# A change to a kernel

A Trainium2 kernel in raw Bass. Each change is traced through the code before it is run; then its result is given, and at the end why.

## The inputs

From the reference program:

~~~python
D_MODEL = 1024
BATCH = 1
SEQ = 1024
DEPTH = 1
CTX_LEN = 256
GRID_W = 64
GLA_HEADS = 4
GLA_DK = 128
GLA_DV = 256
GLA_KW = GLA_HEADS * GLA_DK
GLA_VW = GLA_HEADS * GLA_DV
GATE_RANK = 16
GATE_NORM = 16.0
CHUNK = 64
ROPE_BASE = 10000.0
POOL_WINDOWS = (2, 4, 8, 16)
POOL_GROUPS = 4
POOL_W = D_MODEL
POOL_GW = POOL_W // POOL_GROUPS
EPS = 1e-6
IN_SPLITS = (GLA_KW, GLA_KW, GLA_VW, GLA_VW, GATE_RANK, GATE_RANK, POOL_W, POOL_W, D_MODEL, D_MODEL)
D_IN = 2 * GLA_KW + 2 * GLA_VW + 2 * GATE_RANK + 2 * POOL_W + 2 * D_MODEL
HEAD_DIM = 64
N_HEADS = D_MODEL // HEAD_DIM
N_FOX_HEADS = N_HEADS // 2
N_SB_HEADS = N_HEADS - N_FOX_HEADS
FOX_WIDTH = N_FOX_HEADS * HEAD_DIM
SB_WIDTH = N_SB_HEADS * HEAD_DIM
MIX_WIDTH = FOX_WIDTH + SB_WIDTH
IN_COLS = 3 * FOX_WIDTH + N_FOX_HEADS + 3 * SB_WIDTH
D_FF = ((8 * D_MODEL // 3 + 127) // 128) * 128
CONV_WIDTH = 3
BLOCK_Q = 128
_drawn_inputs = setup_inputs
def setup_inputs(seed=0):
    out = dict(first_inputs(seed))
    for name, value in second_inputs(seed + 1).items():
        if name != "x":
            out[name + "_2"] = value
    return out
def setup_inputs(seed=0):
    import zlib
    import numpy as np
    out = dict(_drawn_inputs(seed))
    spreads = {}
    factors = {'b_mod': 3.776, 'conv_b_2': 5.013}
    for name, (base, spread) in spreads.items():
        noise = np.random.default_rng([zlib.crc32(name.encode()), seed]).standard_normal(out[name].shape)
        drawn = base * np.exp(spread * noise) if base else spread * noise
        out[name] = __import__('jax').numpy.asarray(drawn.astype(out[name].dtype))
    for name, factor in factors.items():
        out[name] = (out[name] * factor).astype(out[name].dtype)
    return out
~~~

## The kernel

This version passes the check below. Parts that the changes do not touch are left out, as marked.

~~~python
import numpy as np
import concourse.bass as bass
from concourse import mybir
F32 = mybir.dt.float32
F32R = mybir.dt.float32r
BF16 = mybir.dt.bfloat16
U8 = mybir.dt.uint8
U16 = mybir.dt.uint16
ALU = mybir.AluOpType
ACT = mybir.ActivationFunctionType
AX = mybir.AxisListType
P = 128
D = 1024
KT = D // P
T = 1024
TT = T // P
TC = 256
NB = 512
EPS = 1e-6
HEADS, DK, DV = 4, 128, 256
RANK = 16
# ... lines 22 to 33 left out
HD = 64
# ... lines 35 to 39 left out
R0 = dict(c=0, cc=8, ng=16, bm=24, bgf=48, bgb=52, gg=56, ps=58, ag=66, fg=74, sg=78, fn=82, fin=90, f1=98)
# ... lines 41 to 46 left out
    jobs, ctx = [("ctx", n) for n in range(3)], 3
# ... lines 48 to 56 left out
PRE_JOBS = pre_jobs()
J_LR = len(PRE_JOBS)
J_GLA = J_LR + 1
# ... lines 60 to 69 left out
class Steps:
# ... lines 71 to 76 left out
    def mark(self, engine, name, ins):
        ins.then_inc(self.sems[engine], 1)
        self.n[engine] += 1
        key = (engine, name)
        assert key not in self.at, key
        self.at[key] = (self.n[engine], self.loop.get(engine))
        return ins
# ... lines 84 to 91 left out
        before, per = self.known.get(loop, (0, 1))
        return before + (n - before) + turn * per
    def wait(self, eng, engine, name, turn=None):
        eng.wait_ge(self.sems[engine], self.value(engine, name, turn))
    def wait_last(self, eng, engine, names, turn=None):
        self.wait(eng, engine, max(names, key=lambda name: self.value(engine, name, 0)), turn)
    def settle(self, engine, eng):
        eng.sem_inc(self.settled[engine], 1)
# ... lines 100 to 102 left out
        self.before = self.n[engine]
# ... lines 104 to 110 left out
def program(nc, a, out, known):
    base = (nc.sbuf_base + 511) // 512 * 512
    KB = 1024
    END = 229344 - base
    def sb(name, off, shape, dt=F32):
        return nc.alloc_sbuf_tensor_at(name, shape, dt, offset=base + off)[tuple(slice(None) for _ in shape)]
    H = [sb("H_hi", 0, [P, KT, T], F32R), sb("H_lo", 32 * KB, [P, KT, T], F32R)]
# ... lines 118 to 122 left out
    par = sb("par", C0, [P, R0_ROWS + R1_ROWS + R2_ROWS])
    ident = sb("ident", C0 + 1152, [P, P])
    ones = sb("ones", C0 + 1664, [P, P])
    lvl = sb("lvl", C0 + 2176, [P, len(LEVELS), P], U8)
    mod = sb("mod", C0 + 3072, [P, 24, 2])
    gsc = sb("gsc", C0 + 3264, [P, KT, 2])
# ... lines 129 to 131 left out
    epsc = sb("epsc", C0 + 4128, [P, 1])
# ... lines 133 to 139 left out
    G = [nc.alloc_psum_tensor(f"G{s}", [P, 2 * NB], F32)[:, :] for s in range(2)]
    S2 = nc.alloc_psum_tensor("S2", [P, 2 * NB], F32)[:, :]
    U2 = nc.alloc_psum_tensor("U2", [P, 2 * NB], F32)[:, :]
    U = [U2[:, 0:NB], U2[:, NB:2 * NB]]
    def scratch(name, shape):
        return nc.dram_tensor(name, shape, F32, kind="Internal").ap()
# ... lines 146 to 149 left out
    sem = nc.alloc_semaphore
    w_landed = [sem("w_landed0"), sem("w_landed1")]
    w_hi_made, w_ready, gemm_done = sem("w_hi_made"), sem("w_ready"), sem("gemm_done")
    S = Steps(known)
    S.start(nc, ("pe", "act", "dve", "pool"))
    engines = {"pe": nc.tensor, "act": nc.scalar, "dve": nc.vector, "pool": nc.gpsimd}
    def passes(slot, mov, tiles, dst, n_cols=T, late=None):
        return products((w_hi[:, slot], w_lo[:, slot]), mov, tiles, dst, n_cols, late)
    def products(weights, mov, tiles, dst, n_cols, late=None):
        (whi, wlo), (hi, lo) = weights, mov
# ... lines 160 to 169 left out
    def gemm(j, slot, mov, freed=None, n_cols=T, kt=KT, pair=None, late=None):
        pe = nc.tensor
        pe.wait_ge(w_ready, j + 1)
        if freed:
            S.wait(pe, *freed)
        passes(slot, mov, range(kt), G[slot] if pair is None else pair, n_cols, late).then_inc(gemm_done, 1)
    def load_w(j, slot, src, kt=KT, first=False):
        if not first:
            nc.sync.wait_ge(w_ready, j - 1)
        nc.sync.dma_start(w_raw[:, slot, 0:kt, :], src).then_inc(w_landed[slot], 16)
    def split_hi(eng, j, slot, landed, kt=KT, first=False):
        eng.wait_ge(w_landed[slot], 16 * (landed - J_GLA // 2))
        if not first:
            eng.wait_ge(gemm_done, j - 1)
        dst, src = w_hi[:, slot, 0:kt, :], w_raw[:, slot, 0:kt, :]
        i = eng.activation(dst, src, ACT.Copy) if eng is nc.scalar else \
# ... lines 186 to 192 stand in the diff
        split_hi(nc.gpsimd, j, slot, landed, kt)
        split_lo(j, slot, kt)
    def slab(w, j):
        return w[bass.ds(j, 1)].rearrange("j p k c -> p (j k) c")
    def settle(eng, turn=None):
        S.settle({nc.scalar: "act", nc.vector: "dve"}[eng], eng)
    def barrier(engine, n):
        eng = engines[engine]
        S.mark(engine, f"phase {n} ended", eng.drain())
        for other in ("pe", "act", "dve"):
            S.wait(eng, other, f"phase {n} ended")
    def after_phase(eng, n):
        for other in ("pe", "act", "dve"):
            S.wait(eng, other, f"phase {n} ended")
    w_in, w_mod = a["w_in"], a["w_mod"]
    o = W0
    def take(name, shape, dt=F32, size=None):
        nonlocal o
        n = int(np.prod(shape[1:])) * {F32: 4, F32R: 4, BF16: 2, U8: 1}[dt]
        step = 512 if n >= 4096 else 32
        at = o = (o + step - 1) // step * step
        o = (o + n + 31) // 32 * 32
        assert o <= END, (name, o, END)
        return sb(name, at, shape, dt)
    hc = [take("hc_hi", [P, KT, TC], F32R), take("hc_lo", [P, KT, TC], F32R)]
    c_at = o
    cT = take("cT", [P, KT, TC])
# ... lines 220 to 236 stand in the diff
    smask = take("smask", [P, T], BF16)
    kc = take("kc", [P, T])
    assert o <= c_at + 8 * KB
    wup = sb("wup", c_at + 8 * KB, [P, 2, HEADS * DK])
# ... lines 241 to 256 left out
    pw = take("pool_work", [P, 2, T])
    assert o <= fourth_at, (o, fourth_at)
    o = fourth_at + 8 * KB
    pz = take("silu_zB", [P, 2, T])
# ... lines 261 to 268 stand in the diff
    pre_w = [(w_hi[:, s, :, :], w_lo[:, s, :, :]) for s in range(2)] + [(w_third[0], w_third[1])]
    pre_w.append((sb("w_fourth_hi", fourth_at, [P, KT, P], F32R), sb("w_fourth_lo", fourth_at + 4 * KB, [P, KT, P], F32R)))
    pre_raw = [sb(f"pre_raw{s}", at, [P, KT, P]) for s, at in enumerate((80 * KB, 84 * KB, 68 * KB, fourth_at + 4 * KB))]
    SLOTS = len(pre_w)
    ALL_PRE = PRE_JOBS + [("lr", 0)]
    BIG = [j for j, (kind, n) in enumerate(PRE_JOBS) if kind in "uz"]
    def pre_src(kind, n):
        if kind == "p":
            return a["w_pool"][n], 2
        if kind in "uz":
            return w_in[W_GROUP + 4 * (n // 2) + n % 2 + (2 if kind == "z" else 0)], KT
        if kind == "lr" or n == 0:
            return w_in[W_LR], KT
        at = GLA_JOBS * (n - 1) if n < 5 else GLA_JOBS * ((n - 5) // 2) + 2 + (n - 5) % 2
        return w_in[W_HEAD + at], KT
    def pre_reader(kind, n):
        return "dve" if kind == "p" else "act", (kind, "job", n)
    def pre_load(j):
        src, kt = pre_src(*ALL_PRE[j])
# ... lines 288 to 300 stand in the diff
        if kind == "p":
            S.wait(pe, "dve", ("pooled lo", n // 2, 1))
        if j >= 2:
            S.wait(pe, *pre_reader(*ALL_PRE[j - 2]))
        mov = hc if kind == "ctx" else d_mov if kind == "p" else H
        products(pre_w[j % SLOTS], mov, range(pre_src(kind, n)[1]), G[j % 2], TC if kind == "ctx" else T).then_inc(gemm_done, 1)
    def broadcast(ap, n):
        return ap.to_broadcast([ap.shape[0], ap.shape[1], n])
    def chunks(v, n=8):
        return v.rearrange("p (c t) -> p c t", c=n)
    def chunk_mask(dst, name):
        g = nc.gpsimd
# ... lines 313 to 344 stand in the diff
            S.wait(sp, "pool", "gate weights cleared")
            sp.dma_start(wup[0:RANK, 0, :], a["w_gate_up_f"]).then_inc(cpar_landed, 16)
            sp.dma_start(wup[RANK:2 * RANK, 1, :], a["w_gate_up_b"]).then_inc(cpar_landed, 16)
            for j in range(3, J_LR + 1):
                if j == 3:
# ... lines 350 to 356 stand in the diff
                    S.wait(sp, "dve", ("pooled", n - 1))
# ... lines 358 to 370 stand in the diff
            pre_split(3)
            chunk_mask(smask, "chunk mask")
            for j in range(4, J_LR + 1):
# ... lines 374 to 433 stand in the diff
                    S.mark("pe", ("ctx gates", d, hh), mm)
            def turn_values(i):
                S.wait(pe, "act", ("ctx", "job", 6 + 2 * i))
                S.wait(pe, *(("act", ("ctx gates", 1, i)) if i < 2 else ("dve", ("vc", i - 2))))
# ... lines 438 to 441 left out
            def turn_keys(d):
                S.wait(pe, "dve", ("ctx keys", d))
                for h in range(2):
                    S.wait(pe, *(("dve", ("vc", 2 + h)) if d == 0 else ("act", ("ctx keys turned", 0, h))))
# ... lines 446 to 448 left out
            def updates(d):
                for h in range(HEADS):
                    S.wait(pe, "act", ("ctx keys turned", d, h // 2))
                    if d == 0 and h < 2:
                        S.wait(pe, "act", ("ctx keys turned", 1, h))
# ... lines 454 to 458 left out
            for j in range(3, J_LR):
# ... lines 460 to 467 left out
                elif b in (14, 15):
                    updates(b - 14)
            S.mark("pe", "phase 2 ended", pe.drain())
            pre_gemm(J_LR)
            after_phase(pe, 2)
# ... lines 473 to 485 stand in the diff
                    S.wait(act, "dve", "ctx squares added")
# ... lines 487 to 510 stand in the diff
                src = G[j % 2]
                if kind == "ctx":
                    src = src[:, 0:TC]
                    if n == 0:
                        src, dst = src[0:2 * RANK], lrc[0:2 * RANK]
                        S.wait(act, "pool", "ctx low rank cleared")
                    elif n < 5:
                        dst = kc[:, (n - 1) * TC:n * TC]
                    else:
                        i = n - 5
                        if i >= 4:
                            S.wait(act, "pe", ("vc turned", i // 2 - 2))
                        dst = vcT[:, (i // 2) % 2, i % 2, :]
                    i = act.activation(dst, src, ACT.Copy)
                elif kind == "u":
                    S.wait(act, "dve", ("pooled", n - 1) if n else "pool pads")
                    i = act.activation(u_in[:, 0:T], src, ACT.Copy)
                else:
                    if n >= 2:
# ... lines 530 to 549 stand in the diff
                    S.wait(act, "pe", ("ctx gates", d, hh))
                    for h in range(2):
                        head = 2 * hh + h
                        i = act.activation(c_g[d][:, d + head * TC:d + (head + 1) * TC], U[hh][:, h * TC:(h + 1) * TC],
                                           ACT.Identity, bias=col("bgb" if d else "bgf", head))
                    S.mark("act", ("ctx gates", d, hh), i)
            def gate_logs():
                S.wait(act, "act", ("ctx gates", 1, 1))
# ... lines 558 to 560 left out
                S.wait(act, "act", "ctx gates abs")
# ... lines 562 to 564 left out
                S.wait(act, "act", "ctx gates exp")
                for d in range(2):
                    S.mark("act", ("ctx gate logs", d), act.activation(c_l[d], c_l[d], ACT.Ln, bias=1.0))
            def keys_turned(d):
                for h in range(2):
# ... lines 570 to 575 stand in the diff
                    act.dma_start(b_d[n], pz[:, n % 2, :]).then_inc(b_stored, 16)
                else:
                    evac(j)
                b = BIG.index(j) if j in BIG else None
# ... lines 580 to 593 left out
            act.wait_ge(s0_stored, 16)
            barrier("act", 2)
        @block.vector
        def _(v):
# ... lines 598 to 657 stand in the diff
                for d in range(2):
                    S.wait(v, "act", ("ctx gate logs", d))
                    S.mark("dve", ("ctx logs", d), v.scalar_tensor_tensor(c_g[d][:, d:d + T], c_g[d][:, d:d + T], 0.0, c_l[d], ALU.min, ALU.subtract))
                S.wait(v, "dve", ("ctx logs", 1))
                S.mark("dve", "ctx last logs", v.tensor_copy(c_t[:, 1, :].unsqueeze(2), chunks(c_g[1][:, 1:T + 1])[:, :, CH - 1:CH]))
# ... lines 663 to 672 left out
            def copy_values(i):
                S.wait(v, "pe", ("vc turned", i))
# ... lines 675 to 686 left out
            def pool_windows(t):
# ... lines 688 to 691 left out
                do(("pool windows", t), v.tensor_tensor(w, cs[:, PAD + half:PAD + half + T], cs[:, PAD - half:PAD - half + T], ALU.subtract))
                v.wait_ge(inv_landed, 16 * (g + 1))
                do(("pool means", t), v.tensor_tensor(w, w, inv, ALU.mult))
                do(("pooled", t), v.tensor_tensor(w, w, u_in[:, 0:T], ALU.subtract))
            def pooled_parts(g):
# ... lines 697 to 702 stand in the diff
                kind, n = PRE_JOBS[j]
                if kind == "u":
                    pool_windows(n)
                    if n == 1:
# ... lines 707 to 734 left out
        raw, sw = take("raw", [P, T]), take("swapped", [P, T])
        L = [take("sums_f", [P, T + 8]), take("sums_b", [P, T + 8])]
        vT = take("vT", [P, T])
        V = take("V", [P, TT, DV])
        E = [take("exps0", [P, T]), take("exps1", [P, T])]
# ... lines 740 to 746 left out
        tab_landed, wup_landed, s_landed, swapped = sem("tables_landed"), sem("wup_landed"), sem("states_landed"), sem("swap_landed")
        gate_stored, a_stored = sem("gates_stored"), sem("a_stored")
        PAIRS = len(LEVELS) + 2
# ... lines 750 to 758 left out
        def _(sp):
# ... lines 760 to 767 left out
            S.wait(sp, "pool", "head gate weights cleared")
            for h in range(HEADS):
                if h:
                    S.wait(sp, "pe", "gates b1", h - 1)
# ... lines 772 to 782 left out
        def _(g):
# ... lines 784 to 793 left out
        def _(pe):
            S.enter("pe", "gla")
            with pe.Fori(0, HEADS) as h:
# ... lines 797 to 819 left out
                for d in range(2):
                    if d:
                        job(1)
                    for n in range(2):
                        S.wait(pe, "act", *((f"gates f{n}", h) if d else (f"summed r{n}", h - 1)))
# ... lines 825 to 887 left out
        def _(act):
# ... lines 889 to 892 left out
            with act.Fori(0, HEADS) as h:
# ... lines 894 to 896 left out
                def swap(turn):
                    for q in range(4):
                        src = q ^ 1
# ... lines 900 to 944 left out
                def exps(w):
                    for e in range(2):
# ... lines 947 to 950 left out
                        src = L[0][:, 0:T] if w == PAIRS - 1 and e == 0 else E[e]
# ... lines 952 to 955 left out
                def gate(i):
# ... lines 957 to 994 left out
        def _(v):
            def do(name, ins):
                return S.mark("dve", name, ins)
# ... lines 998 to 1001 left out
            with v.Fori(0, HEADS) as h:
# ... lines 1003 to 1040 left out
                def exponents(w):
# ... lines 1042 to 1046 left out
                    _, kl, kr = block_view(E[0], s)
                    _, ql, qr = block_view(E[1], s)
# ... lines 1049 to 1053 left out
                def place(w):
# ... lines 1055 to 1114 left out
        def load_pair(j0, w, i, kt=KT):
            for m in range(2):
                load_w(j0 + 2 * i + m, (j0 + m) % 2, slab(w, 2 * i + m), kt)
        def loads_of_8(j0, w, kt=KT, first=0):
            with nc.sync.Fori(first, KT // 2) as i:
                load_pair(j0, w, i, kt)
        def split_pair(j0, i, kt=KT):
# ... lines 1122 to 1126 left out
        def products_of_8(name, j0, mov, kt=KT, late=None, freed=None):
# ... lines 1128 to 1175 left out
        def _(sp):
# ... lines 1177 to 1183 left out
        def _(g):
# ... lines 1185 to 1194 left out
        def _(pe):
# ... lines 1196 to 1203 left out
        def _(act):
# ... lines 1205 to 1241 left out
        def _(v):
            def do(name, ins):
                S.mark("dve", name, ins)
                return name
# ... lines 1246 to 1298 left out
        ON = take("att_out", [P, TT, P])
# ... lines 1300 to 1320 left out
        TILES = [(hh, tt) for hh in range(2) for tt in range(TT)]
# ... lines 1322 to 1335 left out
        def _(sp):
# ... lines 1337 to 1347 left out
        def _(g):
            split(J_FL, J_FL % 2, J_FL // 2 + 1)
            def add_squares(x, i, name):
                for n in range(2):
                    S.wait(g, "act", f"{x} squares {n}", i)
                s = SQ["fs".index(x)]
                S.mark("pool", name, g.tensor_tensor(s, s, osq, ALU.add))
# ... lines 1355 to 1377 left out
        def _(pe):
# ... lines 1379 to 1388 left out
            def scores(i, x, n):
                hh, tt = TILES[n]
# ... lines 1391 to 1404 left out
            def turned(i, x, n):
                maker, made = ("act", f"f probs {n}") if x == "f" else ("dve", f"s probs {n}")
# ... lines 1407 to 1418 left out
            def values(i, x, n):
                hh, tt = TILES[n]
# ... lines 1421 to 1475 left out
        def _(act):
# ... lines 1477 to 1493 left out
            with act.Fori(0, HEADS) as i:
# ... lines 1495 to 1502 left out
                def chain(x, n):
                    hh, tt = TILES[n]
                    w = (tt + 1) * P
                    if x == "f":
                        S.wait(act, "dve", f"f scores {n}", i)
                        S.mark("act", f"f probs {n}", act.activation(pr[n % 2][:, 0:w], pr[n % 2][:, 0:w], ACT.Exp, scale=-1.0,
                                                                     bias=mn[:, n % 2, :], accum_out=rs[:, n % 4, :]))
# ... lines 1510 to 1571 left out
        def _(v):
            def do(name, ins):
                S.mark("dve", name, ins)
                return name
# ... lines 1576 to 1596 left out
            with v.Fori(0, HEADS) as i:
                def me(name):
                    S.wait(v, "dve", name, i)
                def chain(x, n):
                    hh, tt = TILES[n]
# ... lines 1602 to 1623 left out
                def out_of(x, n):
                    hh, tt = TILES[n]
                    src, dst = G[0][:, (n % 2) * NB + HD * hh:(n % 2) * NB + HD * hh + HD], ON[:, tt, HD * hh:HD * hh + HD]
# ... lines 1627 to 1641 left out
                def low_parts(x, m):
                    for hh in range(2):
                        own, other = slice(HD * hh, HD * hh + HD), slice(HD - HD * hh, P - HD * hh)
                        S.wait(v, "act", f"{x} {'qk'[m]} high {hh}", i)
                        high = (Qh, Ks)[m][hh][own, :].bitcast(F32)
# ... lines 1647 to 1725 left out
        def _(sp):
# ... lines 1727 to 1738 left out
        def _(g_):
# ... lines 1740 to 1743 left out
        def _(pe):
# ... lines 1745 to 1764 left out
            for t in range(TT):
                for h in range(2):
                    if t:
                        S.wait(pe, ("act", "dve")[h], f"staged {t - 1}")
                    for b in range(4):
                        k = 4 * h + b
                        if (t, k) == (0, 0):
                            S.wait(pe, "dve", "down2 scaled 0", KT // 2 - 1)
                        if (t, k) == (0, KT - 1):
                            S.wait(pe, "dve", "down2 scaled 1", KT // 2 - 1)
# ... lines 1775 to 1782 left out
        def _(act):
            S.wait(act, "pe", "out2 summed")
            S.mark("act", "out2 root", act.activation(bs[:, 1, :], S2, ACT.Sqrt, scale=1.0 / D, bias=epsc))
            for g, f0, nf, up, down in ffn_jobs():
# ... lines 1787 to 1789 left out
                with act.Fori(0, nf) as f:
                    for m in range(2):
                        S.wait(act, "dve", f"up{g} normed {m}", f)
# ... lines 1793 to 1809 left out
            S.wait(act, "pe", "down2 summed")
            S.mark("act", "down2 root", act.activation(rN, G[0][:, 0:TT], ACT.Sqrt, scale=1.0 / D, bias=epsc))
            S.wait(act, "dve", "down2 rstd")
            for t in range(TT):
                S.wait(act, "pe", f"out turned {t} 0")
# ... lines 1815 to 1818 left out
        def _(v):
            def do(name, ins):
                S.mark("dve", name, ins)
                return name
            S.wait(v, "act", "out2 root")
            do("out2 rstd", v.reciprocal(bs[:, 1, :], bs[:, 1, :]))
            S.wait(v, "dve", "out2 rstd")
            for g, f0, nf, up, down in ffn_jobs():
                S.enter("dve", f"up{g}")
                with v.Fori(0, nf) as f:
# ... lines 1829 to 1841 left out
                    S.wait(v, "act", f"up{g} silu", f)
                    S.wait(v, "dve", f"up{g} conv 1", f)
                    do(f"up{g} act", v.tensor_tensor(tile2(A[1], f).bitcast(F32), gs[:, 0, :], gs[:, 1, :], ALU.mult))
                    S.wait(v, "act", f"up{g} hi", f)
# ... lines 1846 to 1851 left out
                with v.Fori(0, KT // 2) as i:
                    for m in range(2):
# ... lines 1854 to 1856 left out
                        if last:
                            S.wait(v, "act", f"down2 square {m}", i)
                            do(f"down2 sum {m}", v.tensor_tensor(S2, S2, bs[:, m, :], ALU.add))
                            do(f"down2 scaled {m}", v.tensor_scalar(tile2(X2, k), tile2(X2, k), par[:, bass.ds(k + R0["fin"], 1)], None, ALU.mult))
                            S.wait(v, "dve", f"down2 scaled {m}", i)
                S.leave("dve", KT // 2)
            do("down2 squares", v.tensor_copy(bs[:, 0, :], S2))
            S.wait(v, "act", "down2 root")
            do("down2 rstd", v.reciprocal(rN, rN))
            S.wait(v, "dve", "down2 rstd")
            for t in range(TT):
                S.wait(v, "pe", f"out turned {t} 1")
# ... lines 1869 to 1872 left out
        def _(act):
# ... lines 1874 to 1878 left out
def layout(inputs):
    one = {n: np.asarray(v) for n, v in inputs.items()}
    one |= {n: v[0] for n, v in one.items() if n not in ("c_ctx", "final_norm_g", "final_norm_g_2")}
    rows = [one[n].reshape(-1, P) for n in ("c", "c_ctx", "norm_g", "b_mod", "b_gate_f", "b_gate_b", "gla_norm_g", "pool_scale",
                                            "attn_norm_g_2", "fox_out_g_2", "sb_out_g_2", "ffn_norm_g_2", "final_norm_g_2", "final_norm_g",
                                            "conv_b_2")] + [one["conv_w_2"].reshape(-1, P)]
    eight = range(0, D, P)
    return {
# ... lines 1887 to 1893 stand in the diff
        "w_gate_up_b": one["w_gate_up_b"],
        "w_branch_a": slabs(one["w_branch_a"], eight),
        "w_branch_b": slabs(one["w_branch_b"], eight),
        "w_out": slabs(one["w_out"], eight),
        "w_in_2": slabs(one["w_in_2"], ATT_COLS),
# ... lines 1899 to 1927 left out
def kernel(**inputs):
# ... lines 1929 to 1936 left out
    _, steps = write_down({})
    nc, _ = write_down(steps)
    return run(nc, [arrays], core_ids=[0]).results[0]["out"]
~~~

## The check

Each version is built for the chip and then run in the instruction-level simulator with its race detector on. The run must end, and the outputs must be finite and agree with the reference within bounds. A version can fail by a data race, a semaphore race, a deadlock, NaN or inf, wrong values, a read of memory that it has not written, or a refusal by the build. The simulator fills memory that was never written with NaN and refuses most reads of bytes that still belong to an earlier tile.

## Change 1, to the kernel above

~~~diff
--- before.py
+++ after.py
@@ -186,7 +186,7 @@
             eng.tensor_tensor(dst, src, ones.unsqueeze(1).to_broadcast([P, kt, P]), ALU.mult)
         i.then_inc(w_hi_made, 1)
     def split_lo(j, slot, kt=KT):
-        nc.gpsimd.wait_ge(w_hi_made, j + 1)
+        nc.gpsimd.wait_ge(w_hi_made, j + 1 - J_GLA)
         nc.gpsimd.tensor_tensor(w_lo[:, slot, 0:kt, :], w_raw[:, slot, 0:kt, :],
                                 w_hi[:, slot, 0:kt, :].bitcast(F32), ALU.subtract).then_inc(w_ready, 1)
     def split(j, slot, landed, kt=KT):
@@ -220,17 +220,16 @@
     acc = take("squares_added", [P, T])
     s_at = o
     sq = take("sq", [P, 2, T])
-    silp = take("silu_c", [P, KT, P])
-    mrow = [take("modulation_rows0", [P, NB]), take("modulation_rows1", [P, NB])]
     diag = take("rstd_diagonals", [P, TT, P])
     xT = take("xT", [P, KT, T])
-    wm = [sb(f"wm{q}", 16 * KB * q, [P, KT, NB]) for q in range(4)]
-    wm5 = take("wm5", [P, KT, NB])
+    o += 8 * KB
+    wm = [sb(f"wm{q}", 16 * KB * q, [P, 4, KT, P]) for q in range(4)]
+    wm5 = take("wm5", [P, 4, KT, P])
     fourth_at = o
-    wm += [take("wm4", [P, KT, NB]), wm5]
+    wm += [take("wm4", [P, 4, KT, P]), wm5]
     kept_at = o
     rbc = take("ctx_rstd", [P, TC])
-    modr = take("modulation_columns", [P, 24, 2])
+    silp = take("silu_c", [P, KT, 2])
     rstd = take("x_rstd", [P, TT])
     o = c_at
     lrc = take("lrc", [P, TC])
@@ -261,8 +260,7 @@
     assert o <= kept_at, (o, kept_at)
     c_kn = [sb("c_kfT", W0, [P, 8, P]), sb("c_kbT", W0 + 4 * KB, [P, 8, P])]
     par_landed, ident_landed, const_landed = sem("params_landed"), sem("identity_landed"), sem("constants_landed")
-    ctx_landed, x_landed, wm_landed = sem("ctx_landed"), [sem(f"x_landed{k}") for k in range(KT)], [sem(f"wm_landed{q}") for q in range(6)]
-    first_landed = [sem(f"wm0_landed{i}") for i in range(4)]
+    ctx_landed, x_landed, wm_landed = sem("ctx_landed"), [sem(f"x_landed{k}") for k in range(KT)], [[sem(f"wm_landed{q}_{i}") for i in range(4)] for q in range(6)]
     s0_stored, cpar_landed = sem("s0_stored"), sem("ctx_params_landed")
     inv_landed, b_stored = sem("inv_landed"), sem("b_stored")
     pre_landed = [sem(f"pre_landed{s}") for s in range(4)]
@@ -288,13 +286,24 @@
         if j >= SLOTS:
             nc.sync.wait_ge(gemm_done, j - SLOTS + 1)
         nc.sync.dma_start(pre_raw[j % SLOTS][:, 0:kt, :], src).then_inc(pre_landed[j % SLOTS], 16)
+    HI_ON_ACT = [j for j, (kind, n) in enumerate(PRE_JOBS) if j >= 3 and (kind == "ctx" or j in (3, 5))]
+    def pre_hi(eng, j):
+        kt = pre_src(*ALL_PRE[j])[1]
+        hi, raw = pre_w[j % SLOTS][0][:, 0:kt, :], pre_raw[j % SLOTS][:, 0:kt, :]
+        eng.wait_ge(pre_landed[j % SLOTS], 16 * (j // SLOTS + 1))
+        if eng is nc.scalar:
+            S.mark("act", ("hi", "w", j), eng.activation(hi, raw, ACT.Copy))
+        else:
+            S.mark("pool", ("hi", "w", j), eng.tensor_tensor(hi, raw, ones.unsqueeze(1).to_broadcast([P, kt, P]), ALU.mult))
+    def pre_lo(j):
+        kt = pre_src(*ALL_PRE[j])[1]
+        (hi, lo), raw = (t[:, 0:kt, :] for t in pre_w[j % SLOTS]), pre_raw[j % SLOTS][:, 0:kt, :]
+        S.wait(nc.gpsimd, "act" if j in HI_ON_ACT else "pool", ("hi", "w", j))
+        nc.gpsimd.tensor_tensor(lo, raw, hi.bitcast(F32), ALU.subtract).then_inc(w_ready, 1)
     def pre_split(j):
-        kt = pre_src(*ALL_PRE[j])[1]
-        g, hi, lo, raw = nc.gpsimd, *(t[:, 0:kt, :] for t in (*pre_w[j % SLOTS], pre_raw[j % SLOTS]))
-        g.wait_ge(pre_landed[j % SLOTS], 16 * (j // SLOTS + 1))
-        g.tensor_tensor(hi, raw, ones.unsqueeze(1).to_broadcast([P, kt, P]), ALU.mult).then_inc(w_hi_made, 1)
-        g.wait_ge(w_hi_made, j + 1)
-        g.tensor_tensor(lo, raw, hi.bitcast(F32), ALU.subtract).then_inc(w_ready, 1)
+        if j not in HI_ON_ACT:
+            pre_hi(nc.gpsimd, j)
+        pre_lo(j)
     def pre_gemm(j):
         pe, (kind, n) = nc.tensor, ALL_PRE[j]
         pe.wait_ge(w_ready, j + 1)
@@ -313,32 +322,32 @@
         S.mark("pool", f"{name} ones", g.memset(dst, 1.0))
         S.wait(g, "pool", f"{name} ones")
         S.mark("pool", name, g.memset(chunks(dst)[:, :, 0:1], 0.0))
-    NORM_TILES = [("c", k) for k in range(KT)] + [("x", k) for k in range(KT)]
+    HALF = KT // 2
     with nc.Block() as block:
         @block.sync
         def _(sp):
-            def load_mod(q):
-                sp.dma_start(wm[q], w_mod[q]).then_inc(wm_landed[q], 16)
+            def load_mod(q, pieces):
+                n = 4 // pieces
+                for i in range(pieces):
+                    sp.dma_start(wm[q][:, n * i:n * i + n], w_mod[q][:, n * i:n * i + n]).then_inc(wm_landed[q][i], 16)
             def load_x(k):
                 sp.dma_start(xT[:, k, :], a["xT"][k]).then_inc(x_landed[k], 16)
             sp.dma_start(par, a["par"]).then_inc(par_landed, 16)
-            for i in range(4):
-                sp.dma_start(wm[0][:, 2 * i:2 * i + 2, :], w_mod[0, :, 2 * i:2 * i + 2, :]).then_inc(first_landed[i], 16)
-            load_mod(1)
+            load_mod(0, 4)
+            pre_load(0)
+            load_mod(1, 2)
+            pre_load(1)
             sp.dma_start(cT, a["ctxT"]).then_inc(ctx_landed, 16)
-            sp.dma_start(ident, a["identity"]).then_inc(ident_landed, 16)
+            load_mod(2, 2)
+            pre_load(2)
             load_x(0)
             load_x(1)
-            load_mod(2)
-            load_x(2)
-            load_x(3)
-            load_mod(3)
-            for k in range(4, KT):
+            load_mod(3, 2)
+            sp.dma_start(ident, a["identity"]).then_inc(ident_landed, 16)
+            for k in range(2, KT):
                 load_x(k)
-            for j in range(3):
-                pre_load(j)
-            load_mod(4)
-            load_mod(5)
+            load_mod(4, 1)
+            load_mod(5, 1)
             sp.dma_start(lvl, a["levels"]).then_inc(const_landed, 16)
             sp.dma_start(bits, a["bf16_bits"]).then_inc(const_landed, 16)
             sp.dma_start(fbias[0:S_HEADS, :], a["forget_bias_2"]).then_inc(const_landed, 16)
@@ -350,7 +359,7 @@
                     S.wait(sp, "pe", ("modulation", 4))
                 pre_load(j)
                 if j == 6:
-                    S.wait(sp, "dve", ("scaled", "x", KT - 1))
+                    S.wait(sp, "dve", ("scaled", KT - 1))
                     sp.dma_start(inv, a["inv_count"][0]).then_inc(inv_landed, 16)
                 kind, n = ALL_PRE[j]
                 if kind == "u" and n and n % 2 == 0:
@@ -358,13 +367,12 @@
                     sp.dma_start(inv, a["inv_count"][n // 2]).then_inc(inv_landed, 16)
         @block.gpsimd
         def _(g):
-            S.mark("pool", "silu place cleared", g.memset(silp, 0.0))
             S.mark("pool", "ones made", g.memset(ones, 1.0))
             S.mark("pool", "eps made", g.memset(epsc, EPS))
             S.wait(g, "pool", "ones made")
             for j in range(3):
                 pre_split(j)
-            S.wait(g, "dve", ("scaled", "c", KT - 1))
+            S.wait(g, "dve", ("ctx low", 1))
             S.mark("pool", "ctx low rank cleared", g.memset(lrc, 0.0))
             S.wait(g, "pe", "x squares summed")
             S.mark("pool", "gate weights cleared", g.memset(wup, 0.0))
@@ -374,60 +382,46 @@
                 pre_split(j)
         @block.tensor
         def _(pe):
-            def modulation(q):
-                if q:
-                    pe.wait_ge(wm_landed[q], 16)
-                if q >= 2:
-                    S.wait(pe, "act", ("modulation rows", q - 2))
-                for k in range(KT):
-                    if q == 0 and k % 2 == 0:
-                        pe.wait_ge(first_landed[k // 2], 16)
-                    mm = pe.matmul(U[q % 2], silp[:, k, :], wm[q][:, k, :], start=k == 0, stop=k == KT - 1)
-                S.mark("pe", ("modulation", q), mm)
-            def turn_modulation(q):
-                S.wait(pe, "act", ("modulation rows", q))
-                if q:
-                    S.wait(pe, "dve", ("modulation columns", q - 1))
-                for m in range(4):
-                    mm = pe.transpose(G[1][:, NB + m * P:NB + (m + 1) * P], mrow[q % 2][:, m * P:(m + 1) * P], ident)
-                S.mark("pe", ("modulation turned", q), mm)
+            def modulation(q, pieces, tiles=range(4)):
+                for m in tiles:
+                    if m == 0 and q >= 2:
+                        S.wait(pe, "dve", ("modulation", q - 2))
+                    if m % (4 // pieces) == 0:
+                        pe.wait_ge(wm_landed[q][m * pieces // 4], 16)
+                    for k in range(KT):
+                        mm = pe.matmul(U[q % 2][:, 2 * m:2 * m + 2], wm[q][:, m, k, :], silp[:, k, :], start=k == 0, stop=k == KT - 1)
+                if 3 in tiles:
+                    S.mark("pe", ("modulation", q), mm)
             S.wait(pe, "act", "silu made")
-            modulation(0)
-            modulation(1)
-            pe.wait_ge(ident_landed, 16)
-            turn_modulation(0)
+            modulation(0, 4)
+            modulation(1, 2)
+            modulation(2, 2, (0, 1))
             S.wait(pe, "pool", "ones made")
             S.wait(pe, "dve", "ctx squares added")
             S.mark("pe", "ctx squares summed", pe.matmul(G[0][:, 0:TC], ones, rbc, start=True, stop=True))
-            modulation(2)
-            turn_modulation(1)
-            modulation(3)
-            turn_modulation(2)
-            turn_modulation(3)
+            modulation(2, 2, (2, 3))
+            modulation(3, 2)
             S.wait(pe, "dve", ("squares added", KT - 1))
             for t in range(TT):
                 mm = pe.matmul(G[0][:, NB + t:NB + t + 1], acc[:, t * P:(t + 1) * P], ones[:, 0:1], start=True, stop=True)
             S.mark("pe", "x squares summed", mm)
+            S.wait(pe, "dve", ("ctx low", 1))
+            pre_gemm(0)
             S.wait(pe, "dve", "x rstd diagonals")
             for n in range(2):
                 mm = pe.matmul(S2[:, n * NB:(n + 1) * NB], ones, diag[:, 4 * n:4 * n + 4, :].rearrange("p c t -> p (c t)"), start=True, stop=True)
             S.mark("pe", "x rstd spread", mm)
-            S.wait(pe, "dve", ("scaled", "c", KT - 1))
-            pre_gemm(0)
-            modulation(4)
+            modulation(4, 1)
             pre_gemm(1)
-            turn_modulation(4)
-            modulation(5)
+            modulation(5, 1)
             pre_gemm(2)
-            turn_modulation(5)
-            S.wait(pe, "dve", ("modulation columns", 5))
-            S.wait(pe, "dve", ("scaled", "x", KT - 1))
+            S.wait(pe, "dve", ("scaled", KT - 1))
             def ctx_gates(d):
                 if d == 0:
                     S.wait(pe, "act", ("ctx", "job", 0))
                     pe.wait_ge(cpar_landed, 32)
                 for hh in range(2):
-                    S.wait(pe, "act", ("ctx gates", 0, hh) if d else ("modulation rows", 4 + hh))
+                    S.wait(pe, *(("act", ("ctx gates", 0, hh)) if d else ("dve", ("modulation", 4 + hh))))
                     for h in range(2):
                         w = wup[:, d, (2 * hh + h) * DK:(2 * hh + h + 1) * DK]
                         mm = pe.matmul(U[hh][:, h * TC:(h + 1) * TC], w, lrc, start=True, stop=True)
@@ -473,13 +467,7 @@
         @block.scalar
         def _(act):
             act.wait_ge(par_landed, 16)
-            S.wait(act, "pool", "silu place cleared")
-            S.mark("act", "silu made", act.activation(silp[:, :, 0:2], par[:, 0:16].rearrange("p (c k) -> p k c", k=KT), ACT.Silu))
-            def modulation_rows(q):
-                S.wait(act, "pe", ("modulation", q))
-                if q >= 2:
-                    S.wait(act, "pe", ("modulation turned", q - 2))
-                S.mark("act", ("modulation rows", q), act.activation(mrow[q % 2], U[q % 2], ACT.Copy))
+            S.mark("act", "silu made", act.activation(silp, par[:, 0:16].rearrange("p (c k) -> p k c", k=KT), ACT.Silu))
             def square(k):
                 act.wait_ge(x_landed[k], 16)
                 if k in (1, 2):
@@ -487,24 +475,25 @@
                 elif k:
                     S.wait(act, "dve", ("squares added", k - 2))
                 S.mark("act", ("squares", k), act.activation(sq[:, k % 2, :] if k else acc, xT[:, k, :], ACT.Square))
-            def ctx_squares():
-                act.wait_ge(ctx_landed, 16)
-                for i in range(2):
-                    S.mark("act", ("ctx squares", i), act.activation(sq[:, i, :].rearrange("p (k t) -> p k t", k=4), cT[:, 4 * i:4 * i + 4, :], ACT.Square))
-            modulation_rows(0)
-            ctx_squares()
-            square(0)
-            square(1)
-            modulation_rows(1)
+            def ctx_high(h):
+                S.wait(act, "dve", ("ctx normed", h))
+                ks = slice(h * HALF, (h + 1) * HALF)
+                S.mark("act", ("ctx high", h), act.activation(hc[0][:, ks, :], cT[:, ks, :], ACT.Copy))
+            act.wait_ge(ctx_landed, 16)
+            for i in range(2):
+                S.mark("act", ("ctx squares", i), act.activation(sq[:, i, :].rearrange("p (k t) -> p k t", k=4), cT[:, 4 * i:4 * i + 4, :], ACT.Square))
             S.wait(act, "pe", "ctx squares summed")
             S.wait(act, "pool", "eps made")
             S.mark("act", "ctx root", act.activation(rbc, G[0][:, 0:TC], ACT.Sqrt, scale=1.0 / D, bias=epsc))
-            square(2)
-            square(3)
-            modulation_rows(2)
-            for k in range(4, KT):
+            square(0)
+            square(1)
+            ctx_high(0)
+            for k in range(2, KT - 1):
                 square(k)
-            modulation_rows(3)
+            ctx_high(1)
+            square(KT - 1)
+            S.wait(act, "pe", "x squares summed")
+            S.mark("act", "x root", act.activation(rstd, G[0][:, NB:NB + TT], ACT.Sqrt, scale=1.0 / D, bias=epsc))
             def evac(j):
                 kind, n = ALL_PRE[j]
                 act.wait_ge(gemm_done, j + 1)
@@ -530,20 +519,17 @@
                         act.wait_ge(b_stored, 32 * (n // 2))
                     i = act.activation(pz[:, n % 2, :], src, ACT.Silu)
                 S.mark("act", (kind, "job", n), i)
-            for i, (kind, k) in enumerate(NORM_TILES):
-                S.wait(act, "dve", ("normed", kind, k))
-                n, hi, m = (TC, hc[0], 1) if kind == "c" else (T, H[0], 0)
-                S.mark("act", ("hi", kind, k), act.activation(hi[:, k, :], sq[:, i % 2, 0:n], ACT.Identity, bias=mod[:, k, m:m + 1]))
-                if i == 3:
-                    S.wait(act, "pe", "x squares summed")
-                    S.mark("act", "x root", act.activation(rstd, G[0][:, NB:NB + TT], ACT.Sqrt, scale=1.0 / D, bias=epsc))
-                if i == KT + 3:
-                    modulation_rows(4)
-                elif i == KT + 4:
+            for k in range(KT):
+                S.wait(act, "dve", ("normed", k))
+                S.mark("act", ("hi", k), act.activation(H[0][:, k, :], sq[:, k % 2, :], ACT.Identity, bias=mod[:, k, 0:1]))
+                if k == 2:
                     evac(0)
-                elif i == KT + 6:
+                elif k == 3:
+                    pre_hi(act, 4)
+                elif k == 5:
+                    pre_hi(act, 3)
                     evac(1)
-            modulation_rows(5)
+            pre_hi(act, 5)
             evac(2)
             def gates_with_bias(d):
                 for hh in range(2):
@@ -570,6 +556,8 @@
                     S.wait(act, "pe", ("ctx keys turned", d, h))
                     S.mark("act", ("ctx keys turned", d, h), act.activation(c_kn[d][:, 4 * h:4 * h + 4, :], U[h].rearrange("p (i t) -> p i t", i=4), ACT.Copy))
             for j in range(3, J_LR):
+                if j + 3 in HI_ON_ACT:
+                    pre_hi(act, j + 3)
                 kind, n = PRE_JOBS[j]
                 if kind == "p":
                     S.wait(act, "dve", ("p", "job", n))
@@ -598,60 +586,70 @@
             def do(name, ins):
                 S.mark("dve", name, ins)
                 S.wait(v, "dve", name)
-            def modulation_columns(q):
-                S.wait(v, "pe", ("modulation turned", q))
-                S.mark("dve", ("modulation columns", q), v.tensor_copy(modr[:, 4 * q:4 * q + 4, :], G[1][:, NB:2 * NB].rearrange("p (m c) -> p m c", m=4)[:, :, 0:2]))
+            def modulation(q):
+                S.wait(v, "pe", ("modulation", q))
+                ms = slice(4 * q, 4 * q + 4)
+                bias = par[:, R0["bm"] + 4 * q:R0["bm"] + 4 * q + 4]
+                S.mark("dve", ("modulation", q), v.tensor_tensor(mod[:, ms, :], U[q % 2][:, 0:8].rearrange("p (m c) -> p m c", c=2), broadcast(bias.unsqueeze(2), 2), ALU.add))
+                if q in (2, 3):
+                    S.wait(v, "dve", ("modulation", q))
+                    gain = par[:, R0["ng"] + 4 * (q - 2):R0["ng"] + 4 * (q - 2) + 4]
+                    do(("norm scales", q), v.scalar_tensor_tensor(gsc[:, 4 * (q - 2):4 * (q - 2) + 4, :], mod[:, ms, :], 1.0, broadcast(gain.unsqueeze(2), 2), ALU.add, ALU.mult))
             def add_squares(k):
                 S.wait(v, "act", ("squares", k))
                 if k > 1:
                     S.wait(v, "dve", ("squares added", k - 1))
                 S.mark("dve", ("squares added", k), v.tensor_tensor(acc, acc, sq[:, k % 2, :], ALU.add))
+            def ctx_normed(h):
+                for k in range(h * HALF, (h + 1) * HALF):
+                    i = v.tensor_scalar(cT[:, k, :], cT[:, k, :], gsc[:, k, 1:2], mod[:, k, 1:2], ALU.mult, ALU.add)
+                S.mark("dve", ("ctx normed", h), i)
+            def ctx_low(h):
+                ks = slice(h * HALF, (h + 1) * HALF)
+                S.wait(v, "act", ("ctx high", h))
+                S.mark("dve", ("ctx low", h), v.tensor_tensor(hc[1][:, ks, :], cT[:, ks, :], hc[0][:, ks, :].bitcast(F32), ALU.subtract))
+            v.wait_ge(par_landed, 16)
+            modulation(0)
             S.wait(v, "act", ("ctx squares", 1))
             do("ctx halves", v.tensor_tensor(sq[:, 0, :], sq[:, 0, :], sq[:, 1, :], ALU.add))
             do("ctx quarters", v.tensor_tensor(sq[:, 1, 0:NB], sq[:, 0, 0:NB], sq[:, 0, NB:T], ALU.add))
             S.mark("dve", "ctx squares added", v.tensor_tensor(rbc, sq[:, 1, 0:TC], sq[:, 1, TC:NB], ALU.add))
+            modulation(1)
+            S.wait(v, "act", "ctx root")
+            do("ctx rstd", v.reciprocal(rbc, rbc))
+            do("ctx scaled", v.tensor_tensor(cT, cT, rbc.unsqueeze(1).to_broadcast([P, KT, TC]), ALU.mult))
             add_squares(1)
-            modulation_columns(0)
-            S.wait(v, "act", "ctx root")
-            S.mark("dve", "ctx rstd", v.reciprocal(rbc, rbc))
+            modulation(2)
+            ctx_normed(0)
             add_squares(2)
-            add_squares(3)
-            modulation_columns(1)
-            for k in range(4, KT):
+            ctx_low(0)
+            for k in range(3, KT - 1):
                 add_squares(k)
-            modulation_columns(2)
-            modulation_columns(3)
-            v.wait_ge(par_landed, 16)
-            S.wait(v, "dve", ("modulation columns", 3))
-            do("shift, scale", v.tensor_tensor(mod[:, 0:16, :], modr[:, 0:16, :], broadcast(par[:, R0["bm"]:R0["bm"] + 16].unsqueeze(2), 2), ALU.add))
-            do("norm scales", v.scalar_tensor_tensor(gsc, mod[:, 8:16, :], 1.0, broadcast(par[:, R0["ng"]:R0["ng"] + KT].unsqueeze(2), 2), ALU.add, ALU.mult))
-            def norm_step(i, second):
-                kind, k = NORM_TILES[i]
-                n, src, hi, lo, m, r = (TC, cT, *hc, 1, rbc) if kind == "c" else (T, xT, *H, 0, S2)
-                t = sq[:, i % 2, 0:n]
+            modulation(3)
+            ctx_normed(1)
+            add_squares(KT - 1)
+            ctx_low(1)
+            S.wait(v, "act", "x root")
+            v.wait_ge(ident_landed, 16)
+            do("x rstd", v.reciprocal(rstd, rstd))
+            S.mark("dve", "x rstd diagonals", v.tensor_tensor(diag, ident.unsqueeze(1).to_broadcast([P, TT, P]), broadcast(rstd.unsqueeze(2), P), ALU.mult))
+            def norm_step(k, second):
+                t = sq[:, k % 2, :]
                 if not second:
-                    if kind == "x" and k == 0:
-                        S.wait(v, "pe", "x rstd spread")
-                    S.wait(v, "dve", ("scaled", *NORM_TILES[i - 2]) if i >= 2 else ("squares added", KT - 1))
-                    S.mark("dve", ("normed", kind, k), v.scalar_tensor_tensor(t, src[:, k, :], gsc[:, k, m:m + 1], r, ALU.mult, ALU.mult))
+                    S.wait(v, "dve", ("scaled", k - 2) if k >= 2 else ("squares added", KT - 1))
+                    S.mark("dve", ("normed", k), v.scalar_tensor_tensor(t, xT[:, k, :], gsc[:, k, 0:1], S2, ALU.mult, ALU.mult))
                 else:
-                    S.wait(v, "act", ("hi", kind, k))
-                    S.mark("dve", ("scaled", kind, k), v.scalar_tensor_tensor(lo[:, k, :], t, mod[:, k, m:m + 1], hi[:, k, :].bitcast(F32), ALU.add, ALU.subtract))
+                    S.wait(v, "act", ("hi", k))
+                    S.mark("dve", ("scaled", k), v.scalar_tensor_tensor(H[1][:, k, :], t, mod[:, k, 0:1], H[0][:, k, :].bitcast(F32), ALU.add, ALU.subtract))
+            S.wait(v, "pe", "x rstd spread")
             norm_step(0, False)
-            for i in range(len(NORM_TILES)):
-                if i == 5:
-                    S.wait(v, "act", "x root")
-                    do("x rstd", v.reciprocal(rstd, rstd))
-                    S.mark("dve", "x rstd diagonals", v.tensor_tensor(diag, ident.unsqueeze(1).to_broadcast([P, TT, P]), broadcast(rstd.unsqueeze(2), P), ALU.mult))
-                if i + 1 < len(NORM_TILES):
-                    norm_step(i + 1, False)
-                if i == KT + 5:
-                    modulation_columns(4)
-                norm_step(i, True)
-            modulation_columns(5)
-            S.wait(v, "dve", ("modulation columns", 5))
-            S.mark("dve", "gate", v.tensor_tensor(mod[:, 16:24, :], modr[:, 16:24, :],
-                                                  broadcast(par[:, R0["bm"] + 16:R0["bm"] + 24].unsqueeze(2), 2), ALU.add))
+            for k in range(KT):
+                if k + 1 < KT:
+                    norm_step(k + 1, False)
+                if k == 5:
+                    modulation(4)
+                norm_step(k, True)
+            modulation(5)
             S.mark("dve", "gains", v.tensor_tensor(gains, par[:, R0["f1"]:R0["f1"] + KT], par[:, R0["ag"]:R0["ag"] + KT], ALU.mult))
             def decay_sums():
                 S.wait(v, "pool", "chunk mask")
@@ -697,6 +695,7 @@
                 for m in range(2):
                     do(("pooled hi", g, m), v.tensor_copy(d_mov[0][:, m, :], pw[:, m, :]))
                     do(("pooled lo", g, m), v.tensor_tensor(d_mov[1][:, m, :], pw[:, m, :], d_mov[0][:, m, :].bitcast(F32), ALU.subtract))
+            S.wait(v, "dve", ("scaled", KT - 1))
             v.memset(u_in[:, T:T + PAD], 0.0)
             do("pool pads", v.memset(cs[:, 0:PAD + 1], 0.0))
             for j in range(3, J_LR):
@@ -1887,7 +1886,7 @@
         "xT": one["x"].T.reshape(KT, P, T),
         "ctxT": one["ctx"].T.reshape(KT, P, TC).transpose(1, 0, 2),
         "par": np.concatenate(rows).T,
-        "w_mod": one["w_mod"].reshape(KT, P, 6, NB).transpose(2, 1, 0, 3),
+        "w_mod": one["w_mod"].reshape(KT, P, 6, 4, P).transpose(2, 1, 3, 0, 4),
         "w_in": slabs(one["w_in"], IN_COLS),
         "w_pool": np.concatenate([slabs(one["w_pool"][g], (0, P), kt=2) for g in range(4)]),
         "w_gate_up_f": one["w_gate_up_f"],
~~~

### Trace

1. Hunks in order.
 - `split_lo` wait: `w_hi_made` threshold becomes `j + 1 - J_GLA`.
 - Allocation: `silp` shrinks to [P,KT,2] and moves to the kept area. `mrow` and `modr` go, `diag` and `xT` move 8 KB down, `wm*` become [P,4,KT,P].
 - Semaphores: `wm_landed` becomes 6x4, `first_landed` goes.
 - `pre_split` divides into `pre_hi` (ACT or Pool) and `pre_lo`; `HI_ON_ACT` is new.
 - Sync: DMA order changes, and modulation weights load in pieces.
 - Pool: the silu clear goes; the `lrc` clear waits on `("ctx low", 1)`.
 - PE: modulation comes out as columns in U, with no transposes; `pre_gemm(0)` is earlier.
 - ACT: row copies go; `ctx_high`, an earlier `x root` and `pre_hi` calls arrive.
 - DVE: modulation reads PSUM, the context is normalised in place in `cT`, and a wait precedes the pool pads.
 - Host: `w_mod` layout.

2. `w_hi_made`. Does the new threshold match the increments? The pre jobs number J_LR + 1 = J_GLA, and each used to increment it in `pre_split`. None does now. The first later job, j = J_GLA, needs 1, and its `split_hi` gives 1. `w_ready` still gets one increment per pre job from `pre_lo`, so `j + 1` there is unchanged. Consistent.

3. Space. The removed tiles are 4096 + 2·2048 = 8192 bytes, and `o += 8 * KB` replaces them, so `wm5`, `fourth_at` and `kept_at` stay. The kept area shrinks (64 bytes for 192). New early tiles occupy a subset of the old bytes, so the early `pre_raw` and `w_third` writes, already ungated, meet nothing new.

4. Layout of the modulation. Host: reshape (KT,P,6,4,P), transpose (2,1,3,0,4), giving [q,p,m,k,c]. `wm[q][:, m, k, :]` is a 128x128 stationary operand and `silp[:, k, :]` has two moving columns. The output is row c of tile 4q+m, columns c and c_ctx. `mod[:, ms, :]` adds `par` column bm+4q+m. Same values as before.

5. Pieces. q=0: 4 pieces, waits at m=0..3 on index m. q=1,2,3: 2 pieces, waits at m=0 (index 0) and m=2 (index 1). q=4,5: one. `load_mod` uses 4,2,2,2,1,1, and every semaphore is raised to 16 once. For q=2 split as (0,1) then (2,3), the m=2 wait is in the second call, and the mark comes there.

6. Does `start=k == 0` for m=1 spoil m=0 in the same bank? The Trainium skill's PSUM page says the flag clears bits over the bank but not data. Group m=0 is complete by then, so its sums stay.

7. U reuse. Modulation 2 waits for DVE's modulation 0; modulation 3 for 1, 4 for 2, 5 for 3. While DVE reads U[0], PE writes U[1], another bank. `ctx_gates(0)` waits on `("modulation", 4 + hh)` from DVE. G[0] bank 0 holds the context sum, read by ACT before `ctx normed`, hence before `pre_gemm(0)`, which waits `("ctx low", 1)`. `x root` reads bank 1 while a context gemm of 256 columns fills bank 0.

8. Opening order, by hand.
 - DVE: modulation 0, context squares, modulation 1, wait `ctx root`.
 - PE: modulations 0, 1, half of 2, then `ctx squares added`. This is reachable, since DVE marks it needing only ACT's squares and modulation 0.
 - ACT: root, squares 0 and 1, `ctx_high(0)`.
 - DVE reaches `ctx_normed(0)` after square 1 and modulation 2, both free.
 - ACT squares 2..6: square 4 needs added 2, square 6 needs added 4.
 - `ctx_high(1)` needs DVE past add 6 and modulation 3; square 6 is before it.
 - Square 7 needs added 5. Then PE's x sums and `x root`; DVE issues `ctx_low(1)` before it waits for `x root`. No cycle.

9. Operands of the context norm. `ctx_normed(0)` uses `gsc` 0..3 from q=2 and `mod` 0..3 from q=0. `ctx_normed(1)` uses `gsc` 4..7 from q=3 and `mod` 4..7 from q=1. Each `do` waits on DVE's counter, covering earlier marks. `ctx scaled` precedes, also waited. Result: x·r·gain(1+scale)+shift, as before. Only the last of four tensor_scalars is marked; the DVE queue is strict FIFO and the four write disjoint rows.

10. Waits lost with removed blocks. PE's `ident_landed` wait went, yet later transposes use `ident`. PE waits on `"x rstd diagonals"`, which DVE issues after `v.wait_ge(ident_landed, 16)`, so it holds transitively. DVE's `par_landed` wait moved before modulation 0. The silu clear is not needed: ACT writes all of `silp`.

11. Overlays. `lrc`, `smask` and `kc` lie on `cT`; the Pool clear waits on ctx low 1, and evac(1) follows a gemm behind the same wait. `wup` lies on `acc`, cleared after `x squares summed`. H lies on wm0..3: ACT's first H write follows `("normed", 0)`, after `x rstd spread`, after modulation 3. The pads could now lie on `xT` or `sq`: the new `S.wait(v, "dve", ("scaled", KT - 1))` closes that, and modulation 5 before it covers `wm5`.

12. `pre_hi` on ACT. Job 4 is issued at k=3, job 3 at k=5. Load 4 waits gemm_done 1; load 3 waits PE modulation 4, which needs only `wm4` and DVE modulation 2. Load 3 precedes load 4, so ACT at k=3 is released. Slot 3's hi lands on `wm4` after modulation 4. Lo over raw in place waits on hi. Job 5 waits load 5, gated by gemm_done 2. `evac(0)` at k=2 releases `pre_gemm(2)`.

13. Loop: `pre_hi(act, j + 3)` before evac(j). Its load waits gemm_done j, weaker than evac(j)'s j + 1. The extra gate is sync's `("pooled", n - 1)` wait: could ACT stall ahead of the u job it needs? This would require u jobs n-1 and n within two or three places. `pre_jobs` is largely left out, as is whether job 4 is a context job. Nothing printed shows a conflict.

14. Weighing. No printed line shows a fault. The riskiest new access is ACT's hi write into `w_fourth_hi` over `wm4`, closed by sync's `S.wait(sp, "pe", ("modulation", 4))` before load 3. The remaining doubt is a hang through the hidden job order. The forecast is a pass.

Verdict before the run: it passes the check (chance of passing: 83 in 100).

### Result

The version passed the check. It also gave the right result on a Trainium2 chip.

## Why change 1 passed

A near version deadlocked:

~~~text
DeadlockException: Deadlock detected!
simulate(): machine quiescent with 7 timeline(s) still parked — deadlock:
  Core 0: PL waits for an instruction of its own.
  The program has branches, so an instruction said to be still to come may never run.
  Core 0: PL is stuck at I-2671 (TensorTensor, kernel.py:190): w_hi_made (Sem102) is 1 and must be >= 39. PL I-2682 (TensorTensor, kernel.py:186) would add 1, but comes 7 instructions after this wait, on the same engine; 69 more instructions would add to it.
[cut]
~~~

From that version to this one:

~~~diff
--- before.py
+++ after.py
@@ -187,5 +187,5 @@
         i.then_inc(w_hi_made, 1)
     def split_lo(j, slot, kt=KT):
-        nc.gpsimd.wait_ge(w_hi_made, j + 1)
+        nc.gpsimd.wait_ge(w_hi_made, j + 1 - J_GLA)
         nc.gpsimd.tensor_tensor(w_lo[:, slot, 0:kt, :], w_raw[:, slot, 0:kt, :],
                                 w_hi[:, slot, 0:kt, :].bitcast(F32), ALU.subtract).then_inc(w_ready, 1)
~~~

The easiest place to break was the count of `w_hi_made`. In the passing kernel every pre job incremented it, so a later job could wait for `j + 1`. After the change the pre jobs use named marks instead, and only `split_hi` still increments it, first for `j = J_GLA`. The threshold must therefore drop by `J_GLA`, and `nc.gpsimd.wait_ge(w_hi_made, j + 1 - J_GLA)` does that.

The near version keeps `j + 1`. Its message says Pool is stuck at I-2671 with `w_hi_made` at 1 and needing 39. If that is the first later job, which a count of 1 makes likely, `J_GLA` is 38. The changed line then asks for 38 + 1 - 38 = 1, the value already reached. In the near version the next increment named, I-2682, is a Pool instruction 7 places after the wait on the same engine, so Pool can never reach it and the six other timelines stay parked.

The deciding rule comes from the code and the message: a wait may ask only for increments issued before it or on an engine that can still advance. `w_ready` needs no shift, because `pre_lo` still increments it for each pre job.

The trace in hindsight. The forecast was right. Step 2 decided it: one increment from `split_hi` meets a threshold of 1, and the message's 1 against 39 agrees.

Three steps contain false words. Step 5 says "every semaphore is raised to 16 once"; 24 are allocated and 4 + 2 + 2 + 2 + 1 + 1 = 12 are raised, all 12 waited for. Step 12 says modulation 4 "needs only `wm4` and DVE modulation 2"; on PE it also stands behind `pre_gemm(0)` and the wait for `"x rstd diagonals"`. Neither of those depends on load 3, so the conclusion holds.

Step 13 calls sync's `("pooled", n - 1)` wait "the extra gate"; sync also waits for `("scaled", KT - 1)` after load 6, which holds back every later load. ACT makes its last `("hi", k)` before it enters the loop, so that gate opens and the conclusion holds.

Step 13 also rested on `pre_jobs`, mostly left out, and left the spacing of the u jobs open. The result settles that doubt and whether job 4 is a context job.

To carry over. When a change moves some producers off a counting semaphore that a later phase still waits on by absolute job number, recount the increments left before the first later wait and shift the threshold by the number removed.
